# A change to a kernel

A Trainium2 kernel in raw Bass for eight cores. Each change is traced through the code before it is run; then its result is given, and at the end why.

## The inputs

From the reference program:

~~~python
D_MODEL = 1024
BATCH = 32
SEQ = 256
DEPTH = 1
DEC_BATCH = 2
DEC_SEQ = 1024
GRID_W = 64
D_A = 512
N_HEADS_A = 4
HEAD_A = D_A // N_HEADS_A
N_DIRS = 2
D_B = 512
N_POOL_GROUPS = 4
POOL_GROUP = D_B // N_POOL_GROUPS
POOL_WINDOWS = (2, 4, 8, 16)
D_FF = -(-8 * D_MODEL // (3 * 256)) * 256
CHUNK = 32
EPS = 1e-6
SPLITS = [D_A, 2 * D_A, 3 * D_A, 4 * D_A, 5 * D_A, 5 * D_A + D_B, 5 * D_A + D_B + D_MODEL]
IN_COLS = 5 * D_A + D_B + 2 * D_MODEL
def setup_inputs(seed: int = 0) -> dict:
    key = jax.random.key(seed)
    ks = jax.random.split(key, 20)
    nrm = lambda k, shape, scale: jax.random.normal(k, shape, jnp.float32) * scale
    return {
        'x_prompt': nrm(ks[0], (BATCH, SEQ, D_MODEL), 1.0),
        'x_sample': nrm(ks[1], (DEC_BATCH, DEC_SEQ, D_MODEL), 1.0),
        'state_hgrn': nrm(ks[2], (DEC_BATCH, DEPTH, N_DIRS, N_HEADS_A, HEAD_A, HEAD_A), 0.5),
        'c': nrm(ks[3], (DEC_BATCH, D_MODEL), 1.0),
        'c_ctx': nrm(ks[4], (D_MODEL,), 1.0),
        'w_ada': nrm(ks[5], (DEPTH, D_MODEL, 6 * D_MODEL), D_MODEL ** -0.5),
        'b_ada': nrm(ks[6], (DEPTH, 6 * D_MODEL), 0.02),
        'norm1_g': 1.0 + nrm(ks[7], (DEPTH, D_MODEL), 0.05),
        'w_in': nrm(ks[8], (DEPTH, D_MODEL, IN_COLS), D_MODEL ** -0.5),
        'hgrn_lb_logits': nrm(ks[9], (DEPTH + 1, N_DIRS, D_A), 0.5),
        'hgrn_norm_g': 1.0 + nrm(ks[10], (DEPTH, D_A), 0.05),
        'w_branch_a': nrm(ks[11], (DEPTH, D_A, D_MODEL), D_A ** -0.5),
        'pool_w': nrm(ks[12], (DEPTH, N_POOL_GROUPS, POOL_GROUP, POOL_GROUP), POOL_GROUP ** -0.5),
        'pool_scale': 1.0 + nrm(ks[13], (DEPTH, D_B), 0.05),
        'w_branch_b': nrm(ks[14], (DEPTH, D_B, D_MODEL), D_B ** -0.5),
        'w_out': nrm(ks[15], (DEPTH, D_MODEL, D_MODEL), D_MODEL ** -0.5),
        'norm2_g': 1.0 + nrm(ks[16], (DEPTH, D_MODEL), 0.05),
        'w_ffn_in': nrm(ks[17], (DEPTH, D_MODEL, 2 * D_FF), D_MODEL ** -0.5),
        'w_ffn_out': nrm(ks[18], (DEPTH, D_FF, D_MODEL), D_FF ** -0.5),
        'final_g': 1.0 + nrm(ks[19], (D_MODEL,), 0.05),
    }
~~~

## The kernel

This version passes the check below. Parts that the changes do not touch are left out, as marked.

~~~python
import collections
import numpy as np
import ml_dtypes
import concourse.bass as bass
import concourse.mybir as mybir
from concourse.bass_utils import run_bass_kernel_spmd
F32 = mybir.dt.float32
BF16 = mybir.dt.bfloat16
AF = mybir.ActivationFunctionType
ALU = mybir.AluOpType
D = 1024
KC = 8
T = 1280
NT = 10
D_A = 512
D_FF = 2816
FC = 22
IN_COLS = 5120
EPS = 1e-6
CH = 64
NCH = 20
TGS = [(0, 512, 0), (512, 512, 0), (1024, 256, 1)]
N_CORES = 8
SLOT = 4096
def _pool_consts():
    wins = (2, 4, 8, 16)
    p1 = np.zeros((4, 256, 256), np.float32)
    i1 = np.zeros((4, 256), np.float32)
    t = np.arange(256)
    for g, w in enumerate(wins):
        lo = np.clip(t - w // 2, 0, 255)
        hi = np.clip(t + w // 2 - 1, 0, 255)
        for tt in range(256):
            p1[g, tt, lo[tt]:hi[tt] + 1] = 1.0
            cnt = hi[tt] - lo[tt] + 1
            p1[g, tt, tt] -= cnt
            i1[g, tt] = 1.0 / cnt
    p2 = np.zeros((4, 1024, 1024), np.float32)
    i2 = np.zeros((4, 1024), np.float32)
    r = np.arange(16)
    c = np.arange(64)
    for g, w in enumerate(wins):
        rlo, rhi = np.clip(r - w // 2, 0, 15), np.clip(r + w // 2 - 1, 0, 15)
        clo, chi = np.clip(c - w // 2, 0, 63), np.clip(c + w // 2 - 1, 0, 63)
        blk = p2[g].reshape(16, 64, 16, 64)
        for rr in range(16):
            for cc in range(64):
                blk[rr, cc, rlo[rr]:rhi[rr] + 1, clo[cc]:chi[cc] + 1] = 1.0
                cnt = (rhi[rr] - rlo[rr] + 1) * (chi[cc] - clo[cc] + 1)
                blk[rr, cc, rr, cc] -= cnt
                i2[g, rr * 64 + cc] = 1.0 / cnt
    return p1, i1, p2, i2
def _scan_consts():
    s = np.arange(128)[:, None]
    t = np.arange(128)[None, :]
    same = (s // CH) == (t // CH)
    mf = (same & (s <= t)).astype(np.float32)
    mb = (same & (s >= t)).astype(np.float32)
    mf = np.tile(mf, (1, 4))
    mb = np.tile(mb, (1, 4))
    rmask = np.ones((128, 512), np.float32)
    rmask[:, ::CH] = 0.0
    return mf, mb, rmask
def _colT(v, n):
    return np.ascontiguousarray(np.asarray(v, np.float32).reshape(n, 128).T)
def tg_of(i):
    return 0 if i < 4 else (1 if i < 8 else 2)
def plan():
    order = []
    def gate_parts(hh):
        yield [("zog", hh)]
        yield [("proj", hh, 0, 0), ("proj", hh, 0, 1), ("proj", hh, 0, 2)]
        for tg in range(3):
            nxt = tg < 2
            yield [("gA", hh, tg)]
            yield ([("proj", hh, tg + 1, 0)] if nxt else []) + [("gB", hh, tg)]
            yield ([("proj", hh, tg + 1, 1)] if nxt else []) + [("gC", hh, tg)]
            yield ([("proj", hh, tg + 1, 2)] if nxt else []) + [("gD", hh, tg)]
            yield [("gE", hh, tg)]
            yield [("gF", hh, tg)]
        for dr in range(2):
            for part in range(2):
                yield [("tr", hh, dr, part)]
    def scan_parts(hh):
        for step in range(NCH):
            yield [("st", hh, step, 0), ("st", hh, step, 1)]
        for tg in range(3):
            yield [("out", hh, tg)]
    order += [("ada", 0), ("rms", 0, 0), ("ada", 1), ("ada", 2), ("rms", 0, 1), ("ada", 3), ("mod", 0, 0), ("rms", 0, 2),
              ("mod", 0, 1), ("mod", 0, 2)]
    order += [("v", i) for i in range(NT)]
    for part in gate_parts(0):
        order += part
    for hh in range(4):
        a = list(scan_parts(hh))
        b = list(gate_parts(hh + 1)) if hh < 3 else []
        for i in range(max(len(a), len(b))):
            order += a[i] if i < len(a) else []
            order += b[i] if i < len(b) else []
        if hh < 3:
            order.append(("ada", 4 + hh))
    order += [("zp", i) for i in range(NT)]
    order.append(("ada", 7))
    for g in range(4):
        order += [("p1", g, tg) for tg in range(3)] + [("p2", g, tg) for tg in range(3)]
    for n_ in range(8):
        order += [("mrg", n_, tg) for tg in range(3)]
        if n_ < 2:
            order.append(("ada", 8 + n_))
    order += [("wo", n2, tg) for n2 in range(8) for tg in range(3)]
    for tg in range(3):
        order += [("rms", 1, tg), ("mod", 1, tg)]
    for j in range(FC):
        order += [("ff", j, tg) for tg in range(3)]
        if j in (1, 3):
            order.append(("ada", 10 + j // 2))
    order += [("fo", n2, tg) for n2 in range(8) for tg in range(3)]
    for tg in range(3):
        order += [("rms", 2, tg), ("fin", tg)]
    return order
PSUM_OF = {"ada": 1, "rms": 1, "v": 1, "zp": 1, "zog": 3, "proj": 1, "tr": 1, "st": 1, "out": 4, "p1": 1,
           "p2": 1, "mrg": 4, "wo": 1, "ff": 2, "fo": 1}
POOL_OF = {"st": "st", "zog": "g", "proj": "g", "tr": "o", "out": "o"}
BANKS = {"st": (0, 1), "g": (2, 3, 4, 5), "o": (6, 7), "all": tuple(range(8))}
def psum_plan(order):
    turn = {"st": 0, "g": 0, "o": 0, "all": 0}
    full, held, tiles = 0, {}, {}
    for it in order:
        for sub in range(PSUM_OF.get(it[0], 0)):
            pool = POOL_OF.get(it[0], "all")
            b = BANKS[pool][turn[pool] % len(BANKS[pool])]
            turn[pool] += 1
            full += 1
            tiles[(it, sub)] = (b, full, held.get(b))
            held[b] = (it, sub)
    return tiles
def rank_of(order):
    seen, rank = collections.Counter(), {}
    for it in order:
        seen[it[0]] += 1
        rank[it] = seen[it[0]]
    return rank
ORDER = plan()
TILES = psum_plan(ORDER)
N = rank_of(ORDER)
FIRSTS = [(hh, step, dr) for hh in range(4) for step in range(0, NCH, 4) for dr in range(2)]
def build_nc():
    from contextlib import ExitStack
    nc = bass.Bass("TRN2", target_bir_lowering=False)
    def din(name, shape, dt=F32):
        return nc.dram_tensor(name, list(shape), dt, kind="ExternalInput").ap()
    x_d = din("x", [128, KC, T])
    cT_d = din("cT", [128, 16])
    s0_d = din("s0", [5, 2, 4, 128, 128])
    flags_d = din("flags", [128, 10])
    poolA_d = din("poolA", [4, 1024, 1024], BF16)
    poolB_d = din("poolB", [4, 256, 256], BF16)
    invc_d = din("invc", [4, T])
    mf_d = din("mf", [128, 512], BF16)
    mb_d = din("mb", [128, 512], BF16)
    rmask_d = din("rmask", [128, 512])
    idb_d = din("idb", [128, 128], BF16)
    w_ada_d = din("w_ada", [12, 128, KC * 512])
    b_adaT_d = din("b_adaT", [128, 48])
    n1gT_d = din("n1gT", [128, 8])
    n2gT_d = din("n2gT", [128, 8])
    fgT_d = din("fgT", [128, 8])
    w_v_d = din("w_v", [128, KC * 512])
    w_head_d = din("w_head", [4, 128, 4 * KC * 128])
    w_zp_d = din("w_zp", [128, KC * 512])
    w_mrg_d = din("w_mrg", [8, 128, 2 * KC * 128 + 2 * 512])
    lb0T_d = din("lb0T", [128, 8])
    lb1T_d = din("lb1T", [128, 8])
    hngT_d = din("hngT", [128, 4])
    poolw_d = din("poolw", [4, 128, 128])
    pscT_d = din("pscT", [128, 4])
    wout_d = din("wout", [2, 128, KC * 512])
    wffin_d = din("wffin", [11, 128, 4 * KC * 128])
    wffout_d = din("wffout", [8, 128, FC * 128])
    y_d = nc.dram_tensor("y", [128, KC, T], F32, kind="ExternalOutput").ap()
    st_d = nc.dram_tensor("st", [5, 2, 4, 128, 128], F32, kind="ExternalOutput").ap()
    stack = ExitStack()
    with stack:
        ARENA = 212800
        arena = nc.alloc_sbuf_tensor("arena", [128, ARENA // 4], F32)
        base = nc.lookup_mloc(arena).addr
        off = [0]
        def at(name, shape, dt, where):
            return nc.alloc_sbuf_tensor_at(name, list(shape), dt, offset=base + where)
        def alloc(name, shape, dt):
            nbytes = int(np.prod(shape[1:])) * (4 if dt == F32 else 2)
            where = off[0]
            off[0] += (nbytes + 31) // 32 * 32
            assert off[0] <= ARENA, (name, off[0])
            return at(name, shape, dt, where)
        xT = alloc("xT", [128, KC, T], F32)
        hT = alloc("hT", [128, KC, T], BF16)
        ring = alloc("ring", [128, 2, SLOT], BF16)
        identb = alloc("identb", [128, 128], BF16)
        onesb = alloc("onesb", [128, 128], BF16)
        mfm = alloc("mfm", [128, 512], BF16)
        mbm = alloc("mbm", [128, 512], BF16)
        rmask = alloc("rmask", [128, 512], F32)
# ... lines 204 to 227 left out
        obT = alloc("obT", [128, 4, T], BF16)
        ktokB = at("ktokB", [128, 2, 2, NT, 128], BF16, o_ob)
        R0 = off[0]
        qk = alloc("qk", [128, 2, 4, T], BF16)
        vtok = alloc("vtok", [128, NT, 512], BF16)
        zogs = alloc("zogs", [128, 2, T], BF16)
        ktok = alloc("ktok", [128, 2, 2, NT, 128], BF16)
        sbf = alloc("sbf", [128, 2, NCH, 128], BF16)
        csc = alloc("csc", [128, 2, 2, NCH], F32)
        ctmp = alloc("ctmp", [128, 8], F32)
        Xb = alloc("Xb", [128, 2, 2, 128], F32)
        carry = alloc("carry", [128, 2, 128], F32)
        s0t = alloc("s0t", [128, 2, 2, 128], F32)
        sct = alloc("sct", [128, 2, 512], BF16)
        off[0] = max(off[0], R0 + FC * T * 2)
        q32 = alloc("q32", [128, 2, 512], F32)
        LFt = alloc("LFt", [128, 2, 2, 520], F32)
        KKt = alloc("KKt", [128, 2, 2, 512], BF16)
        SGt = alloc("SGt", [128, 2, 2, 512], F32)
        BBt = alloc("BBt", [128, 2, 512], F32)
        pstr = at("pstr", [128, 2, 8 * 1024 + 2 * 256], BF16, R0)
        zpool = at("zpool", [128, NT, 512], BF16, R0 + 34816)
        invb = at("invb", [128, 3, 512], F32, R0 + 45056)
        pmT = at("pmT", [128, 3, 512], BF16, R0 + 51200)
        mergedT = at("mergedT", [128, KC, T], BF16, R0)
        sg32 = at("sg32", [128, 2, 512], F32, R0 + 20480)
        m1 = at("m1", [128, 2, 512], F32, R0 + 24576)
        actT = at("actT", [128, FC, T], BF16, R0)
        banks = [nc.alloc_psum_tensor("ps%d" % i, [128, 512], F32) for i in range(8)]
        def sem(name):
            return stack.enter_context(nc.semaphore(name))
        d_small, d_x = sem("d_small"), [sem("d_x%d" % i) for i in range(3)]
        d_w = [sem("d_w0"), sem("d_w1")]
        d_pa, d_pb = [sem("d_pa0"), sem("d_pa1")], [sem("d_pb0"), sem("d_pb1")]
        d_inv = [sem("d_inv%d" % i) for i in range(3)]
        d_s0 = [[sem("d_s0_%d%d" % (a, b)) for b in range(2)] for a in range(2)]
        d_st, d_y = [sem("d_st0"), sem("d_st1")], sem("d_y")
        t_full, t_sq = sem("t_full"), sem("t_sq")
        a_lb, a_sc, a_sq, a_rs, a_h, a_v, a_zp = [
            sem("a_" + s) for s in ("lb", "sc", "sq", "rs", "h", "v", "zp")]
        a_zog, a_q, a_sg, a_lf, a_cs, a_es, a_el, a_kt = [
            sem("a_" + s) for s in ("zog", "q", "sg", "lf", "cs", "es", "el", "kt")]
        a_osq, a_ors, a_ob, a_gate, a_ff = [sem("a_" + s) for s in ("osq", "ors", "ob", "gate", "ff")]
        v_set, v_lbd, v_om, v_mod, v_G, v_nt, v_v, v_zp = [
            sem("v_" + s) for s in ("set", "lbd", "om", "mod", "G", "nt", "v", "zp")]
        v_bb, v_ct, v_qq, v_kt, v_cz, v_in, v_S, v_car = [
            sem("v_" + s) for s in ("bb", "ct", "qq", "kt", "cz", "in", "S", "car")]
        v_sc, v_on, v_oa, v_pm, v_m, v_mg, v_act, v_res, v_fin = [
            sem("v_" + s) for s in ("sc", "on", "oa", "pm", "m", "mg", "act", "res", "fin")]
        p_z, p_sq, p_kk, p_kd, p_sb = [sem("p_" + s) for s in ("z", "sq", "kk", "kd", "sb")]
        ORDER_OF = {k: [it for it in ORDER if it[0] == k] for k in ("rms", "out")}
        def full(it, sub):
            return TILES[(it, sub)][1]
        def ps_of(it, sub):
            return banks[TILES[(it, sub)][0]]
        def sb_before(hh, step, dr, back):
            q = NCH * hh + step - back
            return N[("st", q // NCH, q % NCH, dr)]
        def freed(it, sub):
            kind, n = it[0], N[it]
            if kind in ("v", "zp"):
                a, v = (a_v, v_v) if kind == "v" else (a_zp, v_zp)
                return (v if it[1] % 2 == 0 else a), it[1] // 2 + 1
            if kind == "proj":
                u = 3 * it[1] + it[2]
                return (a_q, u + 1) if it[3] == 0 else (a_sg, 2 * u + it[3])
            if kind == "tr":
                return (a_kt if it[2] == 0 else v_kt), 2 * (2 * it[1] + it[3] + 1)
            return {
                "ada": ((v_mod, n),), "rms": ((a_rs, 2 * n - 1),),
                "zog": tuple((a_zog, 3 * n - 2 + s) for s in range(3)), "st": ((v_S, n),),
                "out": ((v_sc, 2 * n - 1), (v_sc, 2 * n), (v_on, n), (a_ors, 2 * n - 1)),
                "p1": ((v_pm, n),), "p2": ((a_ob, n),),
                "mrg": ((a_gate, 2 * n - 1), (a_gate, 2 * n), (v_m, 2 * n - 1), (v_m, 2 * n)),
                "wo": ((v_res, n),), "fo": ((v_res, 24 + n),), "ff": ((a_ff, n), (v_act, n)),
            }[kind][sub]
        block = stack.enter_context(nc.Block())
        wblocks, wb_of = [], {}
        def add_block(key, src):
            wb_of[key] = len(wblocks)
            wblocks.append(src)
        for b in range(4):
            add_block(("ada", b), w_ada_d[b])
        add_block("v", w_v_d)
        for h_ in range(4):
            add_block(("h", h_), w_head_d[h_])
            if h_ >= 1:
                add_block(("ada", 3 + h_), w_ada_d[3 + h_])
        add_block("zp", w_zp_d)
        add_block(("ada", 7), w_ada_d[7])
        for n_ in range(8):
            add_block(("m", n_), w_mrg_d[n_])
            if n_ < 2:
                add_block(("ada", 8 + n_), w_ada_d[8 + n_])
        for b in range(2):
            add_block(("o", b), wout_d[b])
        for b in range(11):
            add_block(("f", b), wffin_d[b])
            if b < 2:
                add_block(("ada", 10 + b), w_ada_d[10 + b])
        for b in range(8):
            add_block(("fo", b), wffout_d[b])
        WKEY = {"ada": lambda it: ("ada", it[1]), "v": lambda it: "v", "zp": lambda it: "zp",
                "zog": lambda it: ("h", it[1]), "proj": lambda it: ("h", it[1]), "mrg": lambda it: ("m", it[1]),
                "wo": lambda it: ("o", it[1] // 4), "ff": lambda it: ("f", it[1] // 2), "fo": lambda it: ("fo", it[1])}
        begins, through = {}, {}
        for it in ORDER:
            if it[0] in WKEY:
                k = wb_of[WKEY[it[0]](it)]
                begins.setdefault(k, it)
                through[k] = full(it, PSUM_OF[it[0]] - 1)
        BEGINS = {it: k for k, it in begins.items()}
        def wtile(k, o, shp):
            n_el = int(np.prod(shp))
            return ring[:, k % 2, o:o + n_el].rearrange("p (a b) -> p a b", a=shp[0])
        small = [(cT, cT_d), (identb, idb_d), (badaT, b_adaT_d), (g1c, n1gT_d), (mfm, mf_d), (mbm, mb_d), (rmask, rmask_d),
                 (g2c, n2gT_d), (fgc, fgT_d), (lb0, lb0T_d), (lb1, lb1T_d), (hng, hngT_d), (psc, pscT_d),
                 (flg, flags_d)]
        N_SMALL = 16 * (len(small) + 1)
        def unit(hh, tg):
            return 3 * hh + tg
        def chunk_of(step, dr):
            return step if dr == 0 else NCH - 1 - step
        def kt_of(hh):
            return ktok if hh % 2 == 0 else ktokB
        def st_rank(hh, step, dr):
            return N[("st", hh, step, dr)]
        @block.tensor
        def _(pe):
            def bank_for(it, sub):
                b, _, before = TILES[(it, sub)]
                if before is not None:
                    s, v = freed(*before)
                    pe.wait_ge(s, v)
                return banks[b]
            def feat(pt, w, tg):
                t0, n, g = TGS[tg]
                for kc in range(KC):
                    ins = pe.matmul(pt[:, 0:n], w[:, kc, :], hT[:, kc, t0:t0 + n], start=kc == 0, stop=kc == KC - 1)
                ins.then_inc(t_full, 1)
            for it in ORDER:
                kind = it[0]
                if it in BEGINS:
                    pe.wait_ge(d_w[BEGINS[it] % 2], 16 * (BEGINS[it] // 2 + 1))
                k = wb_of[WKEY[kind](it)] if kind in WKEY else None
                if kind == "ada":
                    wv = wtile(k, 0, (KC, 512))
                    pt = bank_for(it, 0)
                    pe.wait_ge(a_sc, 1)
                    for j in range(4):
                        for kc in range(KC):
                            ins = pe.matmul(pt[:, 2 * j:2 * j + 2], wv[:, kc, j * 128:(j + 1) * 128], scT[:, :, kc],
                                            start=kc == 0, stop=kc == KC - 1)
                    ins.then_inc(t_full, 1)
                elif kind == "rms":
                    _, layer, tg = it
                    t0, n, g = TGS[tg]
                    pt = bank_for(it, 0)
                    pe.wait_ge(v_set, 1)
                    for hf in range(2):
                        if layer == 0:
                            pe.wait_ge(a_sq, 2 * N[it] - 1 + hf)
                        else:
                            pe.wait_ge(p_sq, 2 * (N[it] - 3) - 1 + hf)
                        for j in range(4):
                            ins = pe.matmul(pt[:, 0:n], onesb[:], sqb[:, j, 0:n], start=hf == 0 and j == 0,
                                            stop=hf == 1 and j == 3)
                        if hf == 0:
                            ins.then_inc(t_sq, 1)
                        else:
                            ins.then_inc(t_full, 1)
                elif kind in ("v", "zp"):
                    i = it[1]
                    wv = wtile(k, 0, (KC, 512))
                    pe.wait_ge(a_h, 8 * (tg_of(i) + 1))
                    pt = bank_for(it, 0)
                    for kc in range(KC):
                        ins = pe.matmul(pt[:], hT[:, kc, i * 128:(i + 1) * 128], wv[:, kc, :], start=kc == 0,
                                        stop=kc == KC - 1)
                    ins.then_inc(t_full, 1)
                elif kind == "zog":
                    w = wtile(k, 3 * KC * 128, (KC, 128))
                    for tg in range(3):
                        feat(bank_for(it, tg), w, tg)
                elif kind == "proj":
                    _, hh, tg, which = it
                    feat(bank_for(it, 0), wtile(k, which * KC * 128, (KC, 128)), tg)
                elif kind == "tr":
                    _, hh, dr, part = it
                    tiles = range(8) if part == 0 else range(8, NT)
                    ptb = bank_for(it, 0).bitcast(BF16)
                    pe.wait_ge(v_set, 1)
                    pe.wait_ge(p_kd, 2 * (unit(hh, 1 + part) + 1))
                    for i in tiles:
                        o = (i - 8 * part) * 128
                        ins = pe.transpose(ptb[:, o:o + 128], qk[:, hh % 2, 2 * dr + 1, i * 128:(i + 1) * 128],
                                           identb[:])
                    ins.then_inc(t_full, 1)
                elif kind == "st":
                    _, hh, step, dr = it
# ... lines 428 to 435 left out
                elif kind == "out":
# ... lines 437 to 450 left out
                    for ii in range(ntile):
# ... lines 452 to 456 left out
                        for dr in range(2):
                            for hf in range(2):
                                j = 2 * i + hf
                                c2 = slice(ii * 128 + hf * 64, ii * 128 + (hf + 1) * 64)
                                ins = pe.matmul(po[:, c2], sbf[:, dr, j, :], qk[:, qsl, 2 * dr, j * 64:(j + 1) * 64],
                                                start=False, stop=dr == 1 and hf == 1)
                    ins.then_inc(t_full, 1)
                    pt = bank_for(it, 3)
# ... lines 465 to 488 left out
                elif kind == "mrg":
                    _, n_, tg = it
                    t0, n, g = TGS[tg]
                    feat(bank_for(it, 0), wtile(k, 0, (KC, 128)), tg)
# ... lines 493 to 527 left out
        def _(act):
# ... lines 529 to 532 left out
            for it in ORDER:
                kind = it[0]
                if kind == "rms":
# ... lines 536 to 547 left out
                    act.wait_ge(t_full, full(it, 0))
                    if layer == 0 and tg == 2:
                        act.wait_ge(v_nt, 8)
                    if layer > 0 and tg == 2:
                        act.wait_ge(v_nt if layer == 1 else v_fin, 32 if layer == 1 else 8)
                    act.activation(rstd[:, rs, 0:n], ps_of(it, 0)[:, 0:n], AF.Ln, bias=EPS,
# ... lines 554 to 645 left out
                elif kind == "out":
# ... lines 647 to 656 left out
                    act.activation(rstd[:, 0, 0:n], rstd[:, 0, 0:n], AF.Exp, bias=0.0, scale=-0.5).then_inc(a_ors, 1)
                elif kind == "p2" and it[2] == 2:
                    g = it[1]
                    for tg in range(3):
# ... lines 661 to 682 left out
        def _(dve):
# ... lines 684 to 692 left out
            for it in ORDER:
                kind = it[0]
                if kind == "ada":
                    bb = it[1]
                    dve.wait_ge(t_full, full(it, 0))
# ... lines 698 to 773 left out
                elif kind == "st":
# ... lines 775 to 791 left out
                    else:
                        dve.wait_ge(v_S, st_rank(hh, step - 1, dr))
                    if dr == 0 and first:
                        cj = 1.0
                    elif dr == 0:
# ... lines 797 to 799 left out
                    dve.wait_ge(a_cs, 6 * (hh + 1))
                    if hh + step > 0:
                        dve.wait_ge(p_sb, sb_before(hh, step, dr, 1))
                    dve.wait_ge(t_full, full(it, 0))
                    dve.scalar_tensor_tensor(Xb[:, dr, 1 - a_, :], Xb[:, dr, a_, :], cj, ps_of(it, 0)[:, 0:128],
                                             ALU.mult, ALU.add).then_inc(v_S, 1)
                    if last:
                        dve.wait_ge(v_S, N[it])
                        if m >= 1:
                            dve.wait_ge(d_st[dr], 16 * m)
                        if dr == 0:
                            dve.tensor_scalar(carry[:, dr, :], Xb[:, dr, 1 - a_, :], csc[:, qsl, 0, j:j + 1], None,
                                              ALU.mult, ALU.bypass).then_inc(v_car, 1)
                        else:
                            dve.tensor_copy(carry[:, dr, :], Xb[:, dr, 1 - a_, :]).then_inc(v_car, 1)
                elif kind == "out":
                    _, hh, tg = it
                    t0, n, g = TGS[tg]
                    for dr in range(2):
                        if N[it] > 1:
                            dve.wait_ge(t_full, full(ORDER_OF["out"][N[it] - 2], 2))
                        dve.wait_ge(t_full, full(it, dr))
                        dve.tensor_tensor(sct[:, dr, 0:n], ps_of(it, dr)[:, 0:n], (mfm if dr == 0 else mbm)[:, 0:n],
                                          ALU.mult).then_inc(v_sc, 1)
                    dve.wait_ge(a_ors, 2 * N[it])
                    if N[it] > 1:
                        dve.wait_ge(v_oa, N[it] - 1)
                    dve.tensor_tensor(ntmp[:, 0, 0:n], ps_of(it, 2)[:, 0:n], rstd[:, 0, 0:n],
                                      ALU.mult).then_inc(v_on, 1)
                    dve.wait_ge(v_on, N[it])
                    dve.wait_ge(a_zog, 3 * hh + tg + 1)
                    dve.scalar_tensor_tensor(oaT[:, hh, t0:t0 + n], ntmp[:, 0, 0:n], hng[:, hh:hh + 1],
                                             zogs[:, hh % 2, t0:t0 + n], ALU.mult, ALU.mult).then_inc(v_oa, 1)
                elif kind == "p1" and it[2] == 2:
                    g = it[1]
                    for tg in range(3):
                        n = TGS[tg][1]
                        dve.wait_ge(d_inv[tg], 16 * (g + 1))
                        dve.wait_ge(t_full, full(("p1", g, tg), 0))
                        if g >= 1:
                            dve.wait_ge(t_full, full(("p2", g - 1, tg), 0))
                        dve.tensor_tensor(pmT[:, tg, 0:n], ps_of(("p1", g, tg), 0)[:, 0:n], invb[:, tg, 0:n],
                                          ALU.mult).then_inc(v_pm, 1)
                elif kind == "mrg":
                    _, n_, tg = it
                    t0, n, g = TGS[tg]
                    for br in range(2):
                        dve.wait_ge(a_gate, 2 * N[it] - 1 + br)
                        dve.wait_ge(t_full, full(it, 2 + br))
                        if N[it] > 1:
                            dve.wait_ge(v_mg, N[it] - 1)
                        dve.tensor_tensor(m1[:, br, 0:n], ps_of(it, 2 + br)[:, 0:n], sg32[:, br, 0:n],
                                          ALU.mult).then_inc(v_m, 1)
                    dve.wait_ge(v_m, 2 * N[it])
                    dve.tensor_tensor(mergedT[:, n_, t0:t0 + n], m1[:, 0, 0:n], m1[:, 1, 0:n], ALU.add).then_inc(v_mg, 1)
                elif kind in ("wo", "fo"):
                    _, n2, tg = it
                    t0, n, g = TGS[tg]
                    c0 = 16 if kind == "wo" else 40
                    dve.wait_ge(v_mod, 6 if kind == "wo" else 12)
                    dve.wait_ge(t_full, full(it, 0))
                    dve.scalar_tensor_tensor(xT[:, n2, t0:t0 + n], ps_of(it, 0)[:, 0:n], modT[:, c0 + n2, g:g + 1],
                                             xT[:, n2, t0:t0 + n], ALU.mult, ALU.add).then_inc(v_res, 1)
                elif kind == "ff":
                    _, j, tg = it
                    t0, n, g = TGS[tg]
                    dve.wait_ge(a_ff, N[it])
                    dve.wait_ge(t_full, full(it, 1))
                    dve.tensor_tensor(actT[:, j, t0:t0 + n], ps_of(it, 1)[:, 0:n], ntmp[:, N[it] % 2, 0:n],
                                      ALU.mult).then_inc(v_act, 1)
                elif kind == "fin":
                    tg = it[1]
                    t0, n, g = TGS[tg]
                    dve.wait_ge(a_rs, 2 * (6 + tg + 1))
                    dve.wait_ge(v_res, 24 + N[("fo", 7, tg)])
                    for kc in range(KC):
                        dve.scalar_tensor_tensor(xT[:, kc, t0:t0 + n], xT[:, kc, t0:t0 + n], fgc[:, kc:kc + 1],
                                                 rstd[:, tg % 2, 0:n], ALU.mult, ALU.mult).then_inc(v_fin, 1)
        @block.gpsimd
        def _(pool):
            def load_block(k):
                if k >= 2:
                    pool.wait_ge(t_full, through[k - 2])
                pool.dma_start(out=ring[:, k % 2, 0:wblocks[k].shape[1]], in_=wblocks[k]).then_inc(d_w[k % 2], 16)
            pool.memset(ktok[:].rearrange("p a b c d -> p (a b c d)"), 0.0).then_inc(p_z, 1)
            pool.memset(ktokB[:].rearrange("p a b c d -> p (a b c d)"), 0.0).then_inc(p_z, 1)
            load_block(0)
            for it in ORDER:
                kind = it[0]
                if it in BEGINS and BEGINS[it] + 1 < len(wblocks):
                    load_block(BEGINS[it] + 1)
                if kind == "rms" and it[1] > 0:
                    _, layer, tg = it
                    t0, n, g = TGS[tg]
                    pool.wait_ge(v_res, N[("wo", 7, tg)] if layer == 1 else 24 + N[("fo", 7, tg)])
                    for hf in range(2):
                        if hf == 1:
                            pool.wait_ge(t_sq, N[it])
                        elif layer == 1 and tg == 0:
                            pool.wait_ge(t_full, full(("out", 3, 2), 3))
                        else:
                            pool.wait_ge(t_full, full(ORDER_OF["rms"][N[it] - 2], 0))
                        xs = xT[:, hf * 4:hf * 4 + 4, t0:t0 + n]
                        pool.tensor_tensor(sqb[:, :, 0:n], xs, xs, ALU.mult).then_inc(p_sq, 1)
                elif kind == "gB":
                    _, hh, tg = it
                    n, u = TGS[tg][1], unit(hh, tg)
                    pool.wait_ge(v_om, 2)
                    if u >= 2:
                        pool.wait_ge(p_kd, 2 * (u - 1))
                    for dr in range(2):
                        li = dr * 4 + hh
                        pool.wait_ge(a_sg, 2 * u + dr + 1)
                        pool.tensor_scalar(KKt[:, u % 2, dr, 0:n], SGt[:, u % 2, dr, 0:n], nomlb[:, li:li + 1],
                                           omlb[:, li:li + 1], ALU.mult, ALU.add).then_inc(p_kk, 1)
                elif kind == "gF":
                    _, hh, tg = it
                    t0, n, g = TGS[tg]
                    u = unit(hh, tg)
                    pool.wait_ge(p_kk, 2 * u + 2)
                    if hh >= 2:
                        pool.wait_ge(t_full, full(("out", hh - 2, 2), 2))
                    for dr in range(2):
                        pool.wait_ge(a_el, 2 * u + dr + 1)
                        pool.tensor_tensor(qk[:, hh % 2, 2 * dr + 1, t0:t0 + n], KKt[:, u % 2, dr, 0:n],
                                           LFt[:, u % 2, dr, 8:8 + n], ALU.mult).then_inc(p_kd, 1)
                elif kind == "st":
                    _, hh, step, dr = it
                    j = chunk_of(step, dr)
                    first, m = step % 4 == 0, hh * 5 + step // 4
                    pool.wait_ge(a_cs, 6 * (hh + 1))
                    if first:
                        pool.wait_ge(v_in, 2 * m + dr + 1)
                    else:
                        pool.wait_ge(v_S, st_rank(hh, step - 1, dr))
                    if hh >= 1:
                        pool.wait_ge(t_full, full(("out", hh - 1, 2), 2))
                    if dr == 0 and first:
                        cj = 1.0
                    elif dr == 0:
                        cj = csc[:, hh % 2, 0, j - 1:j]
                    else:
                        cj = csc[:, hh % 2, 1, j:j + 1]
                    pool.tensor_scalar(sbf[:, dr, j, :], Xb[:, dr, step % 2, :], cj, 0.0, ALU.mult,
                                       ALU.add).then_inc(p_sb, 1)
        @block.sync
        def _(sp):
            def x_load(tg):
                t0, n, g = TGS[tg]
                for hf in range(2):
                    sp.dma_start(out=xT[:, 4 * hf:4 * hf + 4, t0:t0 + n],
                                 in_=x_d[:, 4 * hf:4 * hf + 4, t0:t0 + n]).then_inc(d_x[tg], 16)
            x_load(0)
            for tns, src in small:
                sp.dma_start(out=tns[:], in_=src).then_inc(d_small, 16)
            sp.dma_start(out=pw32[:], in_=poolw_d.rearrange("g c d -> c g d")).then_inc(d_small, 16)
            x_load(1)
            x_load(2)
            for it in ORDER:
                kind = it[0]
                if kind == "st":
                    _, hh, step, dr = it
                    m = hh * 5 + step // 4
                    if step % 4 == 0:
                        for q in ((0, 1) if m == 0 else (m + 1,)):
                            if q < 20:
                                if q >= 2:
                                    sp.wait_ge(v_in, 2 * (q - 2) + dr + 1)
                                seg = q % 5 if dr == 0 else 4 - q % 5
                                sp.dma_start(out=s0t[:, dr, q % 2, :],
                                             in_=s0_d[seg, dr, q // 5]).then_inc(d_s0[dr][q % 2], 16)
                    if step % 4 == 3:
                        sp.wait_ge(v_car, 2 * m + dr + 1)
                        sp.dma_start(out=st_d[chunk_of(step, dr) // 4, dr, hh], in_=carry[:, dr, :]).then_inc(d_st[dr], 16)
                elif kind == "p1":
                    _, g, tg = it
                    if tg == 0:
                        if g == 0:
                            sp.wait_ge(t_full, full(("out", 3, 2), 2))
                            sp.wait_ge(v_oa, N[("out", 3, 2)])
                        if g >= 2:
                            sp.wait_ge(t_full, full(("p1", g - 2, 2), 0))
                        pa = pstr[:, g % 2, 0:8192].rearrange("p (a b) -> p a b", a=8)
                        pb = pstr[:, g % 2, 8192:8704].rearrange("p (a b) -> p a b", a=2)
                        sp.dma_start(out=pa, in_=poolA_d[g].rearrange("(st p) t -> p st t", p=128)).then_inc(d_pa[g % 2], 16)
                        sp.dma_start(out=pb, in_=poolB_d[g].rearrange("(st p) t -> p st t", p=128)).then_inc(d_pb[g % 2], 16)
                    if g >= 1:
                        sp.wait_ge(v_pm, 3 * (g - 1) + tg + 1)
                    t0, n, _ = TGS[tg]
                    sp.dma_start(out=invb[:, tg:tg + 1, 0:n],
                                 in_=invc_d[g:g + 1, t0:t0 + n].partition_broadcast(128)).then_inc(d_inv[tg], 16)
                elif kind == "fin":
                    tg = it[1]
                    t0, n, g = TGS[tg]
                    for q in range(4):
                        sp.wait_ge(v_fin, 8 * tg + 2 * q + 2)
                        sp.dma_start(out=y_d[:, 2 * q:2 * q + 2, t0:t0 + n],
                                     in_=xT[:, 2 * q:2 * q + 2, t0:t0 + n]).then_inc(d_y, 16)
            sp.wait_ge(d_y, 16 * 12)
            sp.wait_ge(d_st[0], 16 * 20)
            sp.wait_ge(d_st[1], 16 * 20)
    return nc
_CACHE = {}
def kernel(x_prompt, x_sample, state_hgrn, c, c_ctx, w_ada, b_ada, norm1_g, w_in, hgrn_lb_logits, hgrn_norm_g,
           w_branch_a, pool_w, pool_scale, w_branch_b, w_out, norm2_g, w_ffn_in, w_ffn_out, final_g):
    f32 = lambda a: np.ascontiguousarray(np.asarray(a, dtype=np.float32))
    x_prompt, x_sample, state_hgrn, c, c_ctx = map(f32, (x_prompt, x_sample, state_hgrn, c, c_ctx))
    if "nc" not in _CACHE:
        _CACHE["nc"] = build_nc()
        _CACHE["pc"] = _pool_consts()
        _CACHE["sc"] = _scan_consts()
    nc = _CACHE["nc"]
    p1, i1, p2, i2 = _CACHE["pc"]
    mf, mb, rmask = _CACHE["sc"]
    bf = ml_dtypes.bfloat16
    p1T = np.ascontiguousarray(p1.transpose(0, 2, 1))
    p2T = np.ascontiguousarray(p2.transpose(0, 2, 1))
    poolA_prompt = np.zeros((4, 1024, 1024), np.float32)
    for q in range(4):
        poolA_prompt[:, q * 256:(q + 1) * 256, q * 256:(q + 1) * 256] = p1T
    poolA_prompt = poolA_prompt.astype(bf)
    poolA_sample = p2T.astype(bf)
    poolB = p1T.astype(bf)
    inv_prompt = np.concatenate([np.tile(i1, (1, 4)), i1], axis=1)
    inv_sample = np.concatenate([i2, i1], axis=1)
    lbl = f32(hgrn_lb_logits)
    def kmajor(w):
        w = f32(w)
        return w.reshape(-1, 128, w.shape[1]).transpose(1, 0, 2)
    def tiled(w, width):
        k = kmajor(w)
        return k.reshape(128, k.shape[1], -1, width).transpose(2, 0, 1, 3)
    def flat(a):
        return np.ascontiguousarray(a.reshape(a.shape[:a.ndim - 2] + (-1,)))
# ... lines 1034 to 1052 left out
    for core in range(N_CORES):
# ... lines 1054 to 1064 left out
        else:
# ... lines 1066 to 1071 left out
            pa, inv = poolA_prompt, inv_prompt
        plan.append(segs)
        cT = np.ascontiguousarray(cv.reshape(2, 8, 128).transpose(2, 0, 1).reshape(128, 16))
        m = dict(shared)
        m.update({"x": np.ascontiguousarray(x.T.reshape(KC, 128, T).transpose(1, 0, 2)), "cT": cT, "s0": s0, "flags": flags, "poolA": pa,
                  "invc": np.ascontiguousarray(inv.astype(np.float32))})
        in_maps.append(m)
    res = run_bass_kernel_spmd(nc, in_maps, core_ids=list(range(N_CORES)))
    y_prompt = np.zeros((32, 256, D), np.float32)
# ... lines 1081 to 1094 left out
~~~

## The check

Each version is built for the chip and then run in the instruction-level simulator with its race detector on. The run must end, and the outputs must be finite and agree with the reference within bounds. A version can fail by a data race, a semaphore race, a deadlock, NaN or inf, wrong values, a read of memory that it has not written, or a refusal by the build. The simulator fills memory that was never written with NaN and refuses most reads of bytes that still belong to an earlier tile.

## Change 1, to the kernel above

~~~diff
--- before.py
+++ after.py
@@ -97,23 +97,19 @@
         for i in range(max(len(a), len(b))):
             order += a[i] if i < len(a) else []
             order += b[i] if i < len(b) else []
-        if hh < 3:
-            order.append(("ada", 4 + hh))
+            if i == 6:
+                order.append(("ada", 4 + 2 * hh))
+        order.append(("ada", 5 + 2 * hh))
     order += [("zp", i) for i in range(NT)]
-    order.append(("ada", 7))
     for g in range(4):
         order += [("p1", g, tg) for tg in range(3)] + [("p2", g, tg) for tg in range(3)]
     for n_ in range(8):
         order += [("mrg", n_, tg) for tg in range(3)]
-        if n_ < 2:
-            order.append(("ada", 8 + n_))
     order += [("wo", n2, tg) for n2 in range(8) for tg in range(3)]
     for tg in range(3):
         order += [("rms", 1, tg), ("mod", 1, tg)]
     for j in range(FC):
         order += [("ff", j, tg) for tg in range(3)]
-        if j in (1, 3):
-            order.append(("ada", 10 + j // 2))
     order += [("fo", n2, tg) for n2 in range(8) for tg in range(3)]
     for tg in range(3):
         order += [("rms", 2, tg), ("fin", tg)]
@@ -312,31 +308,31 @@
         for h_ in range(4):
             add_block(("h", h_), w_head_d[h_])
             if h_ >= 1:
-                add_block(("ada", 3 + h_), w_ada_d[3 + h_])
+                add_block(("ada", 2 + 2 * h_), w_ada_d[2 + 2 * h_])
+                add_block(("ada", 3 + 2 * h_), w_ada_d[3 + 2 * h_])
+        for b in range(10, 12):
+            add_block(("ada", b), w_ada_d[b])
         add_block("zp", w_zp_d)
-        add_block(("ada", 7), w_ada_d[7])
         for n_ in range(8):
             add_block(("m", n_), w_mrg_d[n_])
-            if n_ < 2:
-                add_block(("ada", 8 + n_), w_ada_d[8 + n_])
         for b in range(2):
             add_block(("o", b), wout_d[b])
         for b in range(11):
             add_block(("f", b), wffin_d[b])
-            if b < 2:
-                add_block(("ada", 10 + b), w_ada_d[10 + b])
         for b in range(8):
             add_block(("fo", b), wffout_d[b])
         WKEY = {"ada": lambda it: ("ada", it[1]), "v": lambda it: "v", "zp": lambda it: "zp",
                 "zog": lambda it: ("h", it[1]), "proj": lambda it: ("h", it[1]), "mrg": lambda it: ("m", it[1]),
                 "wo": lambda it: ("o", it[1] // 4), "ff": lambda it: ("f", it[1] // 2), "fo": lambda it: ("fo", it[1])}
-        begins, through = {}, {}
+        begins, through, ends = {}, {}, {}
         for it in ORDER:
             if it[0] in WKEY:
                 k = wb_of[WKEY[it[0]](it)]
                 begins.setdefault(k, it)
                 through[k] = full(it, PSUM_OF[it[0]] - 1)
+                ends[k] = it
         BEGINS = {it: k for k, it in begins.items()}
+        LOAD_AFTER = {it: k + 2 for k, it in ends.items() if k + 2 < len(wblocks)}
         def wtile(k, o, shp):
             n_el = int(np.prod(shp))
             return ring[:, k % 2, o:o + n_el].rearrange("p (a b) -> p a b", a=shp[0])
@@ -884,10 +880,9 @@
             pool.memset(ktok[:].rearrange("p a b c d -> p (a b c d)"), 0.0).then_inc(p_z, 1)
             pool.memset(ktokB[:].rearrange("p a b c d -> p (a b c d)"), 0.0).then_inc(p_z, 1)
             load_block(0)
+            load_block(1)
             for it in ORDER:
                 kind = it[0]
-                if it in BEGINS and BEGINS[it] + 1 < len(wblocks):
-                    load_block(BEGINS[it] + 1)
                 if kind == "rms" and it[1] > 0:
                     _, layer, tg = it
                     t0, n, g = TGS[tg]
@@ -942,6 +937,8 @@
                         cj = csc[:, hh % 2, 1, j:j + 1]
                     pool.tensor_scalar(sbf[:, dr, j, :], Xb[:, dr, step % 2, :], cj, 0.0, ALU.mult,
                                        ALU.add).then_inc(p_sb, 1)
+                if it in LOAD_AFTER:
+                    load_block(LOAD_AFTER[it])
         @block.sync
         def _(sp):
             def x_load(tg):
~~~

### Trace

1. The diff, in order.
 - `plan()`: `("ada", 4 + 2 * hh)` goes into the interleave at `i == 6` and `("ada", 5 + 2 * hh)` after each head, for hh 0 to 3. The old ada 4 to 11 places go. This touches TILES, N, the t_full ranks and the "all" bank turn.
 - `add_block`: weight blocks are re-ordered to match; ring slots `k % 2`.
 - `ends` and `LOAD_AFTER`: new tables.
 - gpsimd: `load_block(1)` up front; the load of block k+1 at the begin of k becomes a load of k+2 after the last item of k. Touches ring, d_w and t_full waits.

2. Are all ada items emitted once? `gate_parts` yields 1+1+18+4 = 24 parts and `scan_parts` 23, so `i == 6` occurs for every hh, hh = 3 (b empty, 23 trips) included. Heads give 4,5; 6,7; 8,9; 10,11. With 0 to 3 that is twelve, in ascending order, so N[("ada", b)] = b+1 as before.

3. Block numbers: ada0-3 = 0-3, v = 4, h0 = 5, h1 = 6, ada4 = 7, ada5 = 8, h2 = 9, ada6 = 10, ada7 = 11, h3 = 12, ada8 = 13, ada9 = 14, ada10 = 15, ada11 = 16, zp = 17, m0 = 18. First use in ORDER follows the same sequence. Every block is at most 4096 elements, the slot size.

4. Now two blocks are live at once. h1 (slot 0) is read from `("zog", 1)` at i = 0 to `("proj", 1, 2, 2)` at i = 11, while ada4 (slot 1) is read at i = 6. Could a load overwrite h1? After ada4 the pool runs load_block(9), into slot 1, behind `pool.wait_ge(t_full, through[7])`. Block 8 goes to slot 0 only after proj(1,2,2), behind `through[6]`. No overlap. The old rule, load k+1 at the begin of k, would have waited on a h1 still in use; the new table removes that.

5. Is d_w still exact? Loads 9 then 8 leave numeric order, but each parity has its own semaphore: slot 1 gets 1,3,5,7,9 in order, slot 0 gets 0,2,4,6,8. For ada4 PE waits d_w[1] >= 16*(7//2+1) = 64, four loads. Load k+2 is issued after t_full covers the last matmul of k, and PE began k only after load k's full count; so no two loads of one parity are in flight. The Trainium skill's warning that two DMAs sharing one semaphore may mix their counts does not apply. The last trips: `k + 2 < len(wblocks)` stops the loads, each block from 2 on coming from exactly one predecessor.

6. Can the pool's new waits deadlock? After item `it` the pool blocks until PE completes it. PE at `it` needs, from the pool, loads of the same or an earlier block, the first memsets (p_z) and p_kd, p_sb or p_sq work. Block k was loaded after the end of k-2, which precedes the begin of k. `tr` needs gF of earlier positions. So direct dependence on the pool goes backward in ORDER; bank waits remain.

7. Banks of the moved ada tiles. "all" turns: ada0-3 and three rms take 0 to 6, ten v take 7 to 16. So ada4 is turn 17, bank 1; ada5 bank 2; ada6 bank 3; ada7 bank 4; ada8 bank 5; ada9 bank 6; ada10 bank 7; ada11 bank 0. These banks belong to st, g or o pools, but `held` is shared across pools, so `bank_for` waits for the true previous holder and the next taker waits v_mod.

8. ada4: bank 1 last held by st(0,6,1), freed by v_S from DVE's st item, which comes before ada4 on DVE. Next st(0,7,1) waits v_mod >= 5, DVE's ada4 standing earlier. Closed.

9. ada6, at hh = 1: head-2 gate tiles so far are zog 2,3,4, proj tg0 on 5,2,3, proj tg1 on 4,5,2. Bank 3 holds proj(2,0,2), freed at a_sg 2*6+2 = 14. Pool's gB(2,0), at i = 3, itself waits for that count. ACT reaches it without ada6 as long as its lines follow that order. Closed on the printed side.

10. ada8, at hh = 2: the same pattern puts proj(3,1,1) on bank 5, issued at i = 4. It is freed at a_sg 2*10+1 = 21, an ACT increment for unit 10, whose gA stands at i = 8, after ada8. So PE stops in ada8 until ACT runs ahead of it. Meanwhile DVE stops in `dve.wait_ge(t_full, full(it, 0))` and the pool in load_block(15). Is there a cycle? Only if ACT, on its way to that sigmoid, needs DVE or pool work placed after ada8, such as gF(3,0). Unit buffers are double: `SGt[:, u % 2, dr...]`, `q32` has two slots, so unit 10 reuses unit 8, finished in head 2. Its matmuls are already issued, so t_full is met. Unit 9's gB to gE on DVE and pool all precede ada8.

11. ACT's gate lines are left out. A cycle would need an ACT wait for unit 9's gF products before unit 10's sigmoid; nothing printed asks for that. Pool's gF waits on `a_el`, so data flows from ACT to gF. Not proven, but no printed line makes the cycle.

12. The rest: ada5 (bank 2) and ada7 (bank 4) follow proj tiles whose head has already passed its gates; ada9 (bank 6) follows tr(3,1,0) and ada10 (bank 7) follows tr(3,1,1), freed by v_kt from earlier DVE items; ada11 (bank 0) follows st(3,19,0). The o turn by then is 16+36 = 52, so the last holder of bank 7 is indeed a tr tile. Next takers of 5, 6 and 7 wait v_mod, earlier on DVE.

13. Could an ada's start flags wipe an open accumulation in a bank? The Trainium skill says such a flag clears the bits of the whole bank over the written quadrants. Every PE item closes its groups before the next begins, and the bank's previous reader has been waited for, so nothing open is there. The four ada groups run one after another.

14. Readers of modT: `wo` waits v_mod 6 and reads columns 16 to 23, ada4 and ada5; `fo` waits 12 and reads 40 to 47, ada10 and ada11. Both now come earlier, in the same ascending count. DVE's ada body and the mod item are partly left out: kernel. From zp on, banks merely shift in a rotation whose frees follow `held`.

15. Weighing. Ring reuse, semaphore counts, t_full ranks and bank hand-overs close. The riskiest new access is ada8's write to bank 5 while proj(3,1,1) waits there; `pe.wait_ge(s, v)` with a_sg 21 orders it, and the double-slot `u % 2` buffers should let ACT get there. The forecast is a pass, with a deadlock at ada8 as the remaining risk.

Verdict before the run: it passes the check (chance of passing: 77 in 100).

### Result

The version passed the check. It also gave the right result on a Trainium2 chip.

## Why change 1 passed

A near version deadlocked:

~~~text
DeadlockException: Deadlock detected!
simulate(): machine quiescent with 5 timeline(s) still parked — deadlock:
  Core 0: DVE waits for PL, PL waits for PE, PE waits for DVE.
  Core 0: DVE is stuck at I-6729 (EventSemaphore, just before kernel.py:798): p_sb (Sem171) is 14 and must be >= 15. PL I-8816 (TensorScalarPtr, kernel.py:937) would add 1, but comes 4 instructions after I-8812, where PL is stuck; 145 more instructions would add to it.
[cut]
~~~

From that version to this one:

~~~diff
--- before.py
+++ after.py
@@ -325,5 +325,5 @@
                 "zog": lambda it: ("h", it[1]), "proj": lambda it: ("h", it[1]), "mrg": lambda it: ("m", it[1]),
                 "wo": lambda it: ("o", it[1] // 4), "ff": lambda it: ("f", it[1] // 2), "fo": lambda it: ("fo", it[1])}
-        begins, through = {}, {}
+        begins, through, ends = {}, {}, {}
         for it in ORDER:
             if it[0] in WKEY:
@@ -331,5 +331,7 @@
                 begins.setdefault(k, it)
                 through[k] = full(it, PSUM_OF[it[0]] - 1)
+                ends[k] = it
         BEGINS = {it: k for k, it in begins.items()}
+        LOAD_AFTER = {it: k + 2 for k, it in ends.items() if k + 2 < len(wblocks)}
         def wtile(k, o, shp):
             n_el = int(np.prod(shp))
@@ -879,8 +881,7 @@
             pool.memset(ktokB[:].rearrange("p a b c d -> p (a b c d)"), 0.0).then_inc(p_z, 1)
             load_block(0)
+            load_block(1)
             for it in ORDER:
                 kind = it[0]
-                if it in BEGINS and BEGINS[it] + 1 < len(wblocks):
-                    load_block(BEGINS[it] + 1)
                 if kind == "rms" and it[1] > 0:
                     _, layer, tg = it
@@ -937,4 +938,6 @@
                     pool.tensor_scalar(sbf[:, dr, j, :], Xb[:, dr, step % 2, :], cj, 0.0, ALU.mult,
                                        ALU.add).then_inc(p_sb, 1)
+                if it in LOAD_AFTER:
+                    load_block(LOAD_AFTER[it])
         @block.sync
         def _(sp):
~~~

The change puts ada4 inside head 1's gate work, so two weight blocks are live together. Block 6 (h1) is read until `("proj", 1, 2, 2)` at i = 11, while block 7 (ada4) begins and ends at i = 6. The version holds because `LOAD_AFTER` issues load k+2 after `ends[k]`, where `through[k]` belongs to an item already earlier in `ORDER`. After ada4 the pool loads block 9 behind `through[7]`; block 8 waits for h1's last item.

The near version kept `load_block(BEGINS[it] + 1)`. At ada4 that is `load_block(8)`, whose `pool.wait_ge(t_full, through[k - 2])` means `through[6]`, the full rank of proj(1,2,2), five trips later. The pool stops there before step 7's state copies.

The message fits: `p_sb` is 14, the two copies of steps 0 to 6, and DVE needs 15, which `sb_before(0, 8, 0, 1)` gives for step 8. PE waits for DVE before it can reach i = 11. I-8812 is this load's wait: between the copies of steps 6 and 7 only it needs PE, and the DMA, the `a_cs` wait, the `v_S` wait and the copy follow it, which makes I-8816 the fourth instruction after it. PE's own line is cut.

The rule comes from the code: a wait on an in-order queue must not need an item that depends on that queue's later work. The earlier kernel used the same load line safely, because each block's last reader stood before the next block's first. The version also gave the right result on a chip.

The trace in hindsight. The forecast was right. Step 4 decided it, with step 6: it saw h1 and ada4 overlap, found `through[6]` and `through[7]`, and said the old rule "would have waited on a h1 still in use", which is the near version's stop. Step 15 ranked ada8's bank 5 above the ring, although the ring load is where the near version broke. Steps 10 and 11 rested on ACT's left-out gate lines, and step 14 on partly left-out DVE lines; the pass settles the feared deadlock at ada8 for this version.

To carry over. When an item with its own weight block is moved between uses of another block, check each ring load's wait: the last reader it needs must stand earlier in the shared order than the place where the loading queue stops, or at least must not depend on that queue's later work.
